# A change to a kernel

A Trainium2 kernel in raw Bass. Each change is traced through the code before it is run; then its result is given, and at the end why.

## The inputs

From the reference program:

~~~python
D_MODEL = 1024
BATCH = 1
SEQ = 512
DEPTH = 2
DEC_BATCH = 8
DEC_SEQ = 8
PAST_LEN = 2048
PAGE_SIZE = 128
D_MIX = D_MODEL
RET_HEADS = 4
RET_DK = D_MIX // 2 // RET_HEADS
RET_DV = RET_DK
RET_WIDTH = RET_HEADS * RET_DV
RET_CHUNK = 128
MLA_HEADS = 4
MLA_NOPE = 128
MLA_ROPE = 64
MLA_DV = (D_MIX - RET_WIDTH) // MLA_HEADS
MLA_WIDTH = MLA_HEADS * MLA_DV
Q_RANK = 384
KV_RANK = 256
MLA_SCALE = (MLA_NOPE + MLA_ROPE) ** -0.5
ATTN_BLOCK = 128
ROPE_BASE = 10000.0
EPS = 1e-6
GN_EPS = 1e-5
NEG_INF = -1e30
IN_COLS = 2 * RET_HEADS * RET_DK + 2 * RET_WIDTH + Q_RANK + KV_RANK + MLA_ROPE + MLA_WIDTH
kernel_name = "hymba_retention_mla_decode_step"
_drawn_inputs = setup_inputs
def setup_inputs(seed: int = 0) -> dict:
    key = jax.random.key(seed)
    ks = jax.random.split(key, 24)
    f32 = jnp.float32
    n_pages = PAST_LEN // PAGE_SIZE
    n_used = DEC_BATCH * n_pages
    n_pool = n_used + n_used // 4
    def nrm(k, shape, scale):
        return jax.random.normal(k, shape, f32) * scale
    def gain(k, n):
        return 1.0 + 0.02 * jax.random.normal(k, (DEPTH, n), f32)
    page_table = jax.random.permutation(ks[0], n_pool)[:n_used].reshape(DEC_BATCH, n_pages).astype(jnp.int32)
    return {
        "x_prompt": nrm(ks[1], (BATCH, SEQ, D_MODEL), 1.0),
        "x_sample": nrm(ks[2], (DEC_BATCH, DEC_SEQ, D_MODEL), 1.0),
        "cache_ckv": nrm(ks[3], (DEPTH, n_pool, PAGE_SIZE, KV_RANK), 1.0),
        "cache_kpe": nrm(ks[4], (DEPTH, n_pool, PAGE_SIZE, MLA_ROPE), 1.0),
        "state_ret": nrm(ks[5], (DEPTH, DEC_BATCH, RET_HEADS, RET_DK, RET_DV), 0.5),
        "page_table": page_table,
        "norm_w": gain(ks[6], D_MODEL),
        "w_in": nrm(ks[7], (DEPTH, D_MODEL, IN_COLS), D_MODEL ** -0.5),
        "q_a_norm_w": gain(ks[8], Q_RANK),
        "w_qb": nrm(ks[9], (DEPTH, Q_RANK, MLA_HEADS * (MLA_NOPE + MLA_ROPE)), Q_RANK ** -0.5),
        "qn_w": gain(ks[10], MLA_NOPE),
        "qp_w": gain(ks[11], MLA_ROPE),
        "kv_a_norm_w": gain(ks[12], KV_RANK),
        "kp_w": gain(ks[13], MLA_ROPE),
        "w_kb": nrm(ks[14], (DEPTH, KV_RANK, MLA_HEADS * MLA_NOPE), KV_RANK ** -0.5),
        "kn_w": gain(ks[15], MLA_NOPE),
        "w_vb": nrm(ks[16], (DEPTH, KV_RANK, MLA_HEADS * MLA_DV), KV_RANK ** -0.5),
        "ret_gn_w": gain(ks[17], RET_WIDTH),
        "w_out": nrm(ks[18], (DEPTH, D_MIX, D_MODEL), D_MIX ** -0.5),
    }
def setup_inputs(seed=0):
    import zlib
    import numpy as np
    out = dict(_drawn_inputs(seed))
    spreads = {}
    factors = {'cache_ckv': 2.788,
     'cache_kpe': 5.388,
     'q_a_norm_w': 8.0,
     'qn_w': 8.0,
     'qp_w': 8.0,
     'kv_a_norm_w': 2.865,
     'kp_w': 2.754,
     'kn_w': 8.0,
     'ret_gn_w': 4.887}
    for name, (base, spread) in spreads.items():
        noise = np.random.default_rng([zlib.crc32(name.encode()), seed]).standard_normal(out[name].shape)
        drawn = base * np.exp(spread * noise) if base else spread * noise
        out[name] = __import__('jax').numpy.asarray(drawn.astype(out[name].dtype))
    for name, factor in factors.items():
        out[name] = (out[name] * factor).astype(out[name].dtype)
    return out
~~~

## The kernel

This version passes the check below. Parts that the changes do not touch are left out, as marked.

~~~python
import numpy as np
import concourse.bass as bass
from concourse import mybir
from concourse.alu_op_type import AluOpType as ALU
FP32 = mybir.dt.float32
FP32R = mybir.dt.float32r
INT32 = mybir.dt.int32
ACT = mybir.ActivationFunctionType
AX = mybir.AxisListType
P = 128
DEPTH, D, SEQ = 2, 1024, 512
NB, NT = 8, 8
PAGE, NPAGE, POOL = 128, 16, 160
H, DK = 4, 128
ROPE, QR, KVR = 64, 384, 256
TILES = SEQ // P + 1
S_TILE = TILES - 1
ST = NB * NT
TOK = SEQ + ST
DC = D // P
KC = KVR // P
QC = QR // P
HW = H * DK
# ... lines 24 to 34 left out
PAIRS = NPAGE // 2
HALF = NPAGE // 2
QUARTERS = 4
QPAGES = NPAGE // QUARTERS
KT = NPAGE + 1
HQ = H * NT
# ... lines 41 to 44 left out
def constants():
# ... lines 46 to 64 left out
    step_mask = np.zeros((P, ST))
# ... lines 66 to 76 left out
    at, place_of, cols = 0, {}, []
# ... lines 78 to 84 left out
def build(nc, x_prompt, x_sample, cache_ckv, cache_kpe, state_ret, page_table, norm_w, w_in, q_a_norm_w,
# ... lines 86 to 100 left out
    ident, ones, neg_half = const_view("ident"), const_view("ones"), const_view("neg_half")
# ... lines 102 to 133 left out
    KP_AT = S0_AT - 4 * NPAGE * ROPE
    HT_AT = END - 2 * 4 * DC * SEQ
    at = [HT_AT]
    hT_lo = place("hT_lo", [P, DC, SEQ], FP32R, at)
    hT_hi = place("hT_hi", [P, DC, SEQ], FP32R, at)
    at = [A0]
# ... lines 140 to 144 left out
    for par in range(2):
# ... lines 146 to 151 left out
    at = [NORM_AT]
# ... lines 153 to 159 left out
    at = [A0]
# ... lines 161 to 202 left out
    S = place("S", [P, H, DK], FP32, at)
# ... lines 204 to 221 left out
    at = [QT_AT]
# ... lines 223 to 225 left out
    at = [D0]
    assert NPAGE * KVR <= H * NB * DK
    ckv = [nc.alloc_sbuf_tensor_at("ckv0", [P, NPAGE, KVR], FP32, offset=S0_AT),
           place("ckv1", [P, NPAGE, KVR], FP32, at)]
    kp = [nc.alloc_sbuf_tensor_at("kp0", [P, NPAGE, ROPE], FP32, offset=KP_AT),
# ... lines 231 to 240 left out
    at = [W1_AT]
    cT_hi = place("cT_hi", [P, 2, 2 * KC, P], FP32R, at)
    cT_lo = place("cT_lo", [P, 2, 2 * KC, P], FP32R, at)
    ksq = place("ksq", [P, 2, 2, HQ + HW], FP32, at)
    nope = place("nope", [P, 2, NPAGE, HQ], FP32, at)
    rot = place("rot", [P, 2, NPAGE, HQ], FP32, at)
    kpT = place("kpT", [P, 2, P], FP32, at)
    assert at[0] <= W_END, (at[0], W_END)
    at = [W_END]
# ... lines 250 to 253 left out
    ps = nc.alloc_psum_tensor("ps", [P, 8, 512], FP32)
# ... lines 255 to 260 left out
    NBLK = H * S_TILE
# ... lines 262 to 269 left out
    LAST_TILES = (0, 1, 2, S_TILE, 3)
    def nth(g, t, L):
# ... lines 272 to 277 stand in the diff
    N_PAIR = NB * PAIRS
    W_PAR = (None, 1, 0)
# ... lines 280 to 290 left out
    page_in = [sem(f"page_in{k}") for k in range(2 * QUARTERS)]
# ... lines 292 to 320 left out
    sc_ps, sc_max, p_ok, pT_ps, pT_kept, po_ps, po_ok = (sem(n) for n in
        ("attn_scores_in_psum", "attn_max_ready", "attn_probs_ready", "attn_probs_turned",
         "attn_probs_kept", "attn_out_in_psum", "attn_y_ready"))
    c_turned, c_hi_ok, c_lo_ok, kp_turned, kpT_ok, kk_ps, kk_sq, kk_kept, kk_ss, kk_rs = (sem(n) for n in
        ("page_latents_turned", "page_hi_kept", "page_lo_kept", "page_kpe_turned", "page_kpe_kept",
         "page_keys_in_psum", "page_keys_squared", "page_scores_kept", "page_keys_summed", "page_inv_root"))
    qs_ok, rp_ps, rp_kept, ds_ok, m1_ok, m1_turned, m2_ok, mb_ps, sh_ok, pr_ok = (sem(n) for n in
# ... lines 328 to 336 left out
    running_sems = [out_done, state_out, wsmall_in, xold_in, wout0_in, wout1_in, w_hi_ok, w_lo_ok,
                    c_turned, c_hi_ok, c_lo_ok, kp_turned, kpT_ok, kk_ps, kk_sq, kk_kept, kk_ss, kk_rs,
                    qs_ok, rp_ps, rp_kept, ds_ok, m1_ok, m1_turned, m2_ok, mb_ps, sh_ok, pr_ok,
                    den_ok, den_ps, pv_ps, pv_all, on_ok, ot_ps, pv_ok, dy_ps,
                    y_ready, y_turned, y_hi, y_lo, out_ps, x_new, out_s_moved] + raw_in + page_in
    OUTS = 8
    X_OUTS = 6
# ... lines 344 to 349 stand in the diff
    def _(sp):
        yp_t = y_prompt[0].rearrange("(t p) d -> p t d", p=P)
# ... lines 352 to 381 left out
        for L in range(DEPTH):
# ... lines 383 to 416 left out
            def load_seq(seq, b, wait, quarters=range(QUARTERS)):
                for k in quarters:
                    numbers = [load_page(seq, b, k * QPAGES + n) for n in range(QPAGES)]
                    if wait is not None:
                        sp.wait_ge(pv_ps, (wait + L * NB) * QUARTERS + (k + 1))
                    for n, v in enumerate(numbers):
                        sp.dma_start(kp[b][:, k * QPAGES + n, :], kpe_rows[bass.ds(v, 1), :, :]
                                     .rearrange("l p k -> (l p) k")).then_inc(page_in[QUARTERS * b + k], 16)
                        sp.dma_start(ckv[b][:, k * QPAGES + n, :], ckv_rows[bass.ds(v, 1), :, :]
                                     .rearrange("l p k -> (l p) k")).then_inc(page_in[QUARTERS * b + k], 16)
# ... lines 427 to 435 left out
            sp.wait_ge(po_ok, NBLK)
# ... lines 437 to 487 left out
    def _(pe):
# ... lines 489 to 511 left out
        for L in range(DEPTH):
# ... lines 513 to 557 left out
            def latents(t):
# ... lines 559 to 570 left out
            def v_project(t):
# ... lines 572 to 581 left out
            def q_project(t):
# ... lines 583 to 593 left out
            def k_project(t):
# ... lines 595 to 604 left out
            def k_turn(t):
                pe.wait_ge(k_ok, t + 1)
                for h in range(H):
                    m = pe.transpose(ps[:, 2, h * P:(h + 1) * P], kn[:, h, :], ident)
                m.then_inc(k_turned, 1)
            def q_turn(t):
                n = rows(t)
                pe.wait_ge(q_ok, t + 1)
                if t >= 1:
                    pe.wait_ge(pT_kept, TURN_AFTER[t] + 1)
                for h in range(H):
                    m = pe.transpose(ps[:, 5, h * P:h * P + n], qn[0:n, h, :], ident[0:n, 0:n])
                m.then_inc(q_turned, 1)
            def qp_turn(t):
# ... lines 619 to 635 left out
            def absorb():
# ... lines 637 to 655 left out
            def ret_turn(k):
# ... lines 657 to 670 left out
            def ret_scores(k):
                n = rows(mix_tile(k))
                pe.wait_ge(r_kept, k + 1)
                for h in range(H):
                    m = pe.matmul(ps[0:n, 6, h * P:h * P + n], qkT[:, H + h, 0:n], qkT[:, h, 0:n],
                                  start=True, stop=True)
                m.then_inc(a_ps, 1)
# ... lines 678 to 687 left out
            def step_update(h):
# ... lines 689 to 697 left out
            def ret_out(k):
# ... lines 699 to 720 left out
            def scores(n):
# ... lines 722 to 729 left out
                if n >= 2:
                    pe.wait_ge(po_ok, n - 1)
                keys = (i + 1) * P
# ... lines 733 to 735 left out
            def turn_probs(n):
# ... lines 737 to 746 left out
            def attend(n):
# ... lines 748 to 755 left out
            S1 = L * NB
            def first_pages():
                pe.wait_ge(page_in[0], (1 + L * (NB // 2)) * (2 * QPAGES * 16))
                pe.wait_ge(s_ok, S_TILE)
                for j in range(2):
                    for c in range(KC):
                        m = pe.transpose(ps[:, 6, (2 * j + c) * P:(2 * j + c + 1) * P],
                                         ckv[0][:, j, c * P:(c + 1) * P], ident)
                m.then_inc(c_turned, 1)
            def first_rotary_keys():
                pe.wait_ge(r_norm, TILES)
                pe.transpose(ps[:, 7, 0:P], kp[0][:, 0:2, :].rearrange("p n k -> p (n k)"), ident)\
                    .then_inc(kp_turned, 1)
            pe.wait_ge(wsmall_in, 16 * SMALL * (L + 1))
            latents(0)
            turn_wkb()
            ret_turn(0)
            q_project(0)
            v_project(0)
# ... lines 775 to 892 stand in the diff
                    pe.wait_ge(qs_ok, seq + 1)
                pe.wait_ge(c_lo_ok, n + 1)
                for j in tiles:
                    if not (first and q == 0):
                        pe.wait_ge(kk_kept, n * 2 + (j - 1))
                    elif j == 1:
                        pe.wait_ge(po_ok, NBLK)
                    for c in range(KC):
                        a = (cT_hi[:, par, 2 * j + c, :], cT_lo[:, par, 2 * j + c, :])
# ... lines 902 to 904 left out
                                m = pe.matmul(ps[:, 1 + 2 * j + side, 0:CUT], x, w[:, c, w0:w0 + CUT],
                                              start=c == 0 and k == 0, stop=c == KC - 1 and k == 2)
# ... lines 907 to 916 stand in the diff
            def tail_max_turn(s):
                pe.wait_ge(m1_ok, s + 1)
                pe.transpose(ps[:, 7, O_MT:O_MT + P], m1[:, :], ident).then_inc(m1_turned, 1)
# ... lines 920 to 923 left out
            def tail_attend(s, b):
                pe.wait_ge(pr_ok, s + 1)
                for n in range(NPAGE):
                    g = n % GROUPS
                    m = pe.matmul(ps[g * HQ:(g + 1) * HQ, 7, O_PV:O_PV + KVR], Pr[:, b, n, :], ckv[b][:, n, :],
                                  start=n < GROUPS, stop=False)
                    if n % QPAGES == QPAGES - 1:
# ... lines 931 to 945 left out
                    m = pe.matmul(ps[:, 7, o:o + HQ], on_s[:, c * P:(c + 1) * P], fold, start=True, stop=True)
                m.then_inc(ot_ps, 1)
# ... lines 948 to 964 stand in the diff
                        if q == 4:
                            tail_attend(seq - 1, 1 - b)
                        if q == 5:
                            tail_den(seq - 1)
                        if q == 6:
                            tail_turn(seq - 1)
            def y_turn(t):
                n = rows(t)
                if t == S_TILE:
                    pe.wait_ge(y_ready, L + 1)
# ... lines 975 to 983 stand in the diff
                    for c in range(4):
                        m = pe.transpose(ps[:, Y_BANKS[half], c * P:c * P + n], zc(t, c0 + c * P, P), ident[0:n, 0:n])
# ... lines 986 to 994 left out
            def out_begin(g, t):
                if g == 0:
                    if t == 0:
                        pe.wait_ge(w_lo_ok, N_W * L + 4 * (NG + 1))
                    pe.wait_ge(y_lo, N_Y * L + 2 * (t + 1))
# ... lines 1000 to 1008 stand in the diff
                    pe.wait_ge(x_new, N_OUT * L + NTH[g - 1, t])
# ... lines 1010 to 1027 left out
            last = S1 + NB - 1
# ... lines 1029 to 1061 left out
    def _(act):
        def keep_hi(t, banks, turned, n0, kept, scale, halves=range(2)):
            n = rows(t)
            for half in halves:
# ... lines 1066 to 1068 left out
                act.activation(hT_s[:, cs, 0:ST] if t == S_TILE else hT_hi[:, cs, t * P:t * P + n],
                               ps[:, banks[u % len(banks)], :].rearrange("p (c n) -> p c n", c=4)[:, :, 0:n],
                               ACT.Copy, scale=scale).then_inc(kept, 1)
        act.wait_ge(cleared, 1)
        act.activation(stat[:, 47:48], stat[:, 47:48], ACT.Copy)
        for L in range(DEPTH):
# ... lines 1075 to 1167 left out
            def tanh(t):
                n = rows(t)
                act.wait_ge(lat_ok, TILES)
                act.wait_ge(z_kept, (NG - 1) * TILES + t + 1)
                if t >= 2:
                    act.wait_ge(gate_ok, t - 1)
                act.activation(gate[0:n, t % 2, :], zc(t, C_GA, HW), ACT.Tanh, scale=0.5).then_inc(gate_tanh, 1)
            def keep_latents(t):
# ... lines 1176 to 1180 left out
                act.activation(ql_hi[:, t % 2, :, 0:n],
                               ps[:, 1, 0:QC * P].rearrange("p (c n) -> p c n", c=QC)[:, :, 0:n],
                               ACT.Copy).then_inc(lat_kept, 1)
                act.activation(cl_hi[:, t % 2, :, 0:n],
                               ps[:, 0, 0:KC * P].rearrange("p (c n) -> p c n", c=KC)[:, :, 0:n],
                               ACT.Copy).then_inc(lat_kept, 1)
                act.activation(kpeT[0:ROPE, t * P:t * P + n], ps[0:ROPE, 0, KC * P:KC * P + n], ACT.Copy)\
                    .then_inc(lat_kept, 1)
            def keep_v(t):
                act.wait_ge(v_ps, t + 1)
                act.activation(V[:, t, :], ps[:, 2, :], ACT.Copy).then_inc(v_kept, 1)
            def square_q(t):
                n = rows(t)
                act.wait_ge(q_ps, t + 1)
                if t >= 1:
                    act.wait_ge(q_ss, t)
                act.activation(qsq[0:n, :, :].rearrange("p h k -> p (h k)").rearrange("p (b n) -> p b n", b=2),
                               ps[0:n, 0:2, 0:384], ACT.Square).then_inc(q_sq, 1)
            def square_k(t):
                n = rows(t)
                act.wait_ge(k_ps, t + 1)
                if t >= 1:
                    act.wait_ge(k_ss, t)
                act.activation(ksq_p[0:n, :, :], ps[0:n, 2, :].rearrange("p (h k) -> p h k", h=H), ACT.Square)\
                    .then_inc(k_sq, 1)
            def keep_k(t):
                act.wait_ge(k_turned, t + 1)
                act.activation(knT[:, :, t * P:(t + 1) * P],
                               ps[:, 2, :].rearrange("p (h n) -> p h n", h=H), ACT.Copy).then_inc(k_kept, 1)
            def keep_q(t):
                n = rows(t)
                act.wait_ge(q_turned, t + 1)
                if t >= 2:
                    act.wait_ge(sc_ps, H * (t - 1))
                act.activation(qnT[:, t % 2, :, 0:n],
                               ps[:, 5, :].rearrange("p (h n) -> p h n", h=H)[:, :, 0:n],
                               ACT.Copy, scale=qkn_w[:, 0:1]).then_inc(q_kept, 1)
            def keep_qp(t):
# ... lines 1219 to 1227 left out
                else:
                    if t >= 2:
                        act.wait_ge(sc_ps, H * (t - 1))
                    act.activation(qpT[0:ROPE, t % 2, :, 0:n], src, ACT.Copy).then_inc(qp_kept, 1)
            def keep_absorbed():
                act.wait_ge(absorb_ps, 1)
                for c in range(KC):
                    act.activation(qt32[:, c, :, :, :].rearrange("p b h q -> p h b q"),
                                   ps[:, 2, c * H * ST:(c + 1) * H * ST].rearrange("p (h b q) -> p h b q", h=H, b=NB),
                                   ACT.Copy).then_inc(absorb_kept, 1)
# ... lines 1238 to 1241 left out
            def ret_keep(k):
                n = rows(mix_tile(k))
                act.wait_ge(r_turned, k + 1)
                if k >= 1:
                    act.wait_ge(o_ps, k)
                act.activation(qkT[:, :, 0:n], ps[:, 6:8, :].rearrange("p b (h n) -> p (b h) n", h=H)[:, :, 0:n],
                               ACT.Copy).then_inc(r_kept, 1)
            def keep_read():
                act.wait_ge(qs_ps, 1)
                act.activation(read[:, :, :], ps[:, 6:8, :], ACT.Copy).then_inc(qs_kept, 1)
            def step_scale(h):
                act.wait_ge(up_ok, h + 1)
                act.activation(S0[:, h, :, :], S0[:, h, :, :], ACT.Copy, scale=float(np.exp(NT * np.float64(LOG_G[h]))))\
                    .then_inc(up_scaled, 1)
            def probs(n):
# ... lines 1257 to 1264 left out
            def keep_probs(n):
                i = n // H
                act.wait_ge(pT_ps, n + 1)
                if n >= 2:
                    act.wait_ge(po_ps, n - 1)
                act.activation(prT[:, n % 2, 0:(i + 1) * P], ps[:, 5, 0:(i + 1) * P], ACT.Copy).then_inc(pT_kept, 1)
            S1 = L * NB
            def first_pages_hi():
                act.wait_ge(c_turned, S1 * PAIRS + 1)
                act.activation(cT_hi[:, 0, :, :].rearrange("p a n -> p (a n)"), ps[:, 6, :], ACT.Copy)\
                    .then_inc(c_hi_ok, 1)
            def keep_first_rotary_keys():
# ... lines 1277 to 1319 stand in the diff
            keep_probs(4)
# ... lines 1321 to 1363 stand in the diff
            def keep_pair(n, q, first):
# ... lines 1365 to 1375 stand in the diff
                    act.wait_ge(kk_ss, n - 1)
                for j in range(2):
                    act.wait_ge(kk_ps, n * 2 + (j + 1))
                    act.activation(ksq[:, q % 2, j, :].rearrange("p (s c) -> p s c", s=2),
                                   ps[:, 1 + 2 * j:3 + 2 * j, 0:CUT], ACT.Square).then_inc(kk_sq, 1)
# ... lines 1381 to 1387 stand in the diff
                act.activation(Pr[:, b, :, :], Ssc[:, b, :, :], ACT.Exp).then_inc(pr_ok, 1)
            def split_out(g, chunks=range(4)):
                n = OG[g + 1] - OG[g]
                for k in chunks:
# ... lines 1392 to 1402 left out
                    act.activation(dst[:, 2 * k:2 * k + 2, 0:n], src, ACT.Copy).then_inc(w_hi_ok, 1)
            def move_out(g, L):
# ... lines 1405 to 1408 left out
                act.activation(out_s[:, 0:n_cols], ps[ST:P, BANK[S_TILE], 0:n_cols], ACT.Copy).then_inc(out_s_moved, 1)
            def keep_y_hi(t):
                keep_hi(t, Y_BANKS, y_turned, N_Y * L, y_hi, 0.5)
            def sequence(seq, b, first, last):
                for q in range(PAIRS):
# ... lines 1414 to 1416 left out
                    if q == 0 and not first:
                        act.wait_ge(ds_ok, seq * 2 - 1)
# ... lines 1419 to 1431 left out
            last = S1 + NB - 1
# ... lines 1433 to 1445 left out
    def _(dve):
# ... lines 1447 to 1463 left out
        for L in range(DEPTH):
# ... lines 1465 to 1579 left out
            half = ROPE // 2
            def latents(t):
# ... lines 1582 to 1602 left out
            def latents_lo(t):
                n = rows(t)
                dve.wait_ge(lat_kept, 3 * t + 1)
                dve.tensor_tensor(ql_lo(t)[:, :, 0:n], ps[:, 1, 0:QC * P].rearrange("p (c n) -> p c n", c=QC)[:, :, 0:n],
                                  ql_hi[:, t % 2, :, 0:n].bitcast(FP32), ALU.subtract)
                dve.wait_ge(lat_kept, 3 * t + 3)
                dve.tensor_tensor(cl_lo[:, t % 2, :, 0:n], ps[:, 0, 0:KC * P].rearrange("p (c n) -> p c n", c=KC)[:, :, 0:n],
                                  cl_hi[:, t % 2, :, 0:n].bitcast(FP32), ALU.subtract).then_inc(lat_lo, 1)
# ... lines 1611 to 1617 left out
            def sum_k(t):
                dve.wait_ge(k_sq, t + 1)
                dve.tensor_reduce(stat[0:rows(t), 32:36], ksq_p[0:rows(t), :, :], AX.X, ALU.add).then_inc(k_ss, 1)
            def scale_qp(t):
# ... lines 1622 to 1631 left out
            def scale_qn(t):
# ... lines 1633 to 1642 left out
            def scale_k(t):
                dve.wait_ge(k_rs, t + 1)
                if t >= 1:
                    dve.wait_ge(k_turned, t)
                dve.tensor_tensor(kn[:, :, :], ps[:, 2, :].rearrange("p (h k) -> p h k", h=H),
                                  rstat[:, 32:36].rearrange("p (h o) -> p h o", o=1).to_broadcast((P, H, DK)),
                                  ALU.mult).then_inc(k_ok, 1)
            def gates(t):
                n = rows(t)
                dve.wait_ge(gate_tanh, t + 1)
                dve.scalar_tensor_tensor(out=zc(t, C_GA, HW), in0=gate[0:n, t % 2, :],
                                         scalar=1.0, in1=zc(t, C_GA, HW), op0=ALU.add, op1=ALU.mult)
                dve.drain()
                dve.sem_inc(gate_ok, 1)
# ... lines 1657 to 1674 left out
            def ret_mask(k):
# ... lines 1676 to 1684 left out
            def ret_stats(k):
# ... lines 1686 to 1694 left out
            def ret_state(k):
# ... lines 1696 to 1704 left out
            def ret_norm(k):
# ... lines 1706 to 1718 left out
            def attn_max(n):
                i = n // H
                dve.wait_ge(sc_ps, n + 1)
                diag = ps[:, 3 + n % 2, i * P:(i + 1) * P]
                dve.tensor_tensor(diag, diag, const_view("future"), ALU.add)
                dve.drain()
                dve.tensor_reduce(mx[:, n, 1:2], ps[:, 3 + n % 2, 0:(i + 1) * P], AX.X, ALU.max, negate=True)\
                    .then_inc(sc_max, 1)
            def attn_out(n):
                i, h = divmod(n, H)
                dve.wait_ge(po_ps, n + 1)
                dve.reciprocal(mx[:, n, 3:4], mx[:, n, 2:3])
                dve.drain()
                y = z[:, i, C_GA + h * DK:C_GA + (h + 1) * DK]
                dve.scalar_tensor_tensor(out=y, in0=ps[:, 3 + n % 2, 0:DK], scalar=mx[:, n, 3:4], in1=y,
                                         op0=ALU.mult, op1=ALU.mult).then_inc(po_ok, 1)
            S1 = L * NB
# ... lines 1736 to 1742 left out
            def first_queries():
                dve.drain()
                beside_w(S1, 0)
            def first_pages_lo():
                dve.wait_ge(c_hi_ok, S1 * PAIRS + 1)
                dve.tensor_tensor(cT_lo[:, 0, :, :].rearrange("p a n -> p (a n)"), ps[:, 6, :],
                                  cT_hi[:, 0, :, :].rearrange("p a n -> p (a n)").bitcast(FP32),
                                  ALU.subtract).then_inc(c_lo_ok, 1)
            def clear():
                dve.memset(am[ST:P, :, 0:ST], 0.0)
                dve.memset(c_new[ST:P, :], 0.0)
# ... lines 1754 to 1851 stand in the diff
            dve.memset(m1[:, HQ:P], 0.0)
            dve.memset(mdiag[:, :], 0.0)
            dve.drain()
# ... lines 1855 to 1862 stand in the diff
                hs, k = divmod(q, PAIRS // 2)
                c0 = HQ * (1 - b)
# ... lines 1865 to 1867 left out
            def half_scores(s, b, hs):
                dve.wait_ge(rp_kept, s * PAIRS + (hs + 1) * (PAIRS // 2))
                dve.wait_ge(kk_rs, s * PAIRS + (hs + 1) * (PAIRS // 2))
                half = slice(hs * HALF, (hs + 1) * HALF)
                dve.tensor_tensor(Tn[:, :, :].rearrange("p n (h q) -> p n h q", h=H),
                                  nope[:, b, half, :].rearrange("p n (h q) -> p n h q", h=H),
# ... lines 1874 to 1876 left out
                dve.tensor_tensor(Ssc[:, b, half, :], rot[:, b, half, :], Tn[:, :, :], ALU.add).then_inc(ds_ok, 1)
# ... lines 1878 to 1884 left out
            def tail_diag(s):
# ... lines 1886 to 1888 left out
                dve.tensor_scalar(mdiag[0:HQ, :], ident[0:HQ, 0:HQ], m2[:, 0:1], None, ALU.mult).then_inc(m2_ok, 1)
# ... lines 1890 to 1971 left out
            last = S1 + NB - 1
# ... lines 1973 to 2003 left out
    def _(pool):
# ... lines 2005 to 2016 left out
        for L in range(DEPTH):
# ... lines 2018 to 2054 left out
            def qp_root(t):
                n = rows(t)
                pool.wait_ge(q_ss, t + 1)
                inv_root(rstat[0:n, 28:32], stat[0:n, 28:32], pool_tmp[0:n, 28:32], 4, 1.0 / ROPE, EPS, qp_rs, n)
            def qn_root(t):
                n = rows(t)
                pool.wait_ge(q_ss, t + 1)
                inv_root(rstat[0:n, 24:28], stat[0:n, 24:28], pool_tmp[0:n, 24:28], 4, 1.0 / DK, EPS, qn_rs, n)
            def rope_q(t):
                n = rows(t)
                half = ROPE // 2
# ... lines 2066 to 2078 left out
            def k_root(t):
                n = rows(t)
                pool.wait_ge(k_ss, t + 1)
                if t >= 1:
                    pool.wait_ge(k_ok, t)
                inv_root(rstat[0:n, 32:36], stat[0:n, 32:36], pool_tmp[0:n, 32:36], 4, 1.0 / DK, EPS, k_rs, n)
            def ret_root(k):
                n = rows(mix_tile(k))
                pool.wait_ge(r_mean, k + 1)
                if k >= 1:
                    pool.wait_ge(r_norm, k)
                inv_root(rstat[0:n, 40:44], mv[0:n, :, 1], pool_tmp[0:n, 40:44], 4, 1.0, GN_EPS, r_rs, n)
            def ret_y(k):
                t = mix_tile(k)
                pool.wait_ge(r_norm, k + 1)
                pool.tensor_tensor(zc(t, C_GR, HW), zc(t, C_GR, HW), on[0:rows(t), :], ALU.mult).then_inc(y_ret, 1)
            def step_mask(h):
                if h >= 1:
                    pool.wait_ge(up_ps, h)
                v = zc(S_TILE, C_V + h * DK, DK).rearrange("p (o k) -> p o k", o=1)
                own = const_view("own")[0:ST, :].rearrange("p (b o) -> p b o", o=1)
                pool.tensor_tensor(vm[0:ST, :, :], v.to_broadcast((ST, GROUPS, DK)),
                                   own.to_broadcast((ST, GROUPS, DK)), ALU.mult).then_inc(vm_ok, 1)
            def pads():
                pool.memset(qp_s[:, :, :, :, :], 0.0)
                pool.drain()
                pool.memset(qpT[ROPE:P, :, :, :], 0.0)
                pool.memset(kpeT[ROPE:P, :], 0.0)
# ... lines 2107 to 2140 stand in the diff
            k_root(S_TILE)
            ret_root(S_TILE)
            ret_y(S_TILE)
            S1 = L * NB
# ... lines 2145 to 2147 left out
            def pair_norms(n, s, q, first):
                hs, k = divmod(q, PAIRS // 2)
                c = slice(2 * k, 2 * k + 2)
# ... lines 2151 to 2186 left out
~~~

## The check

Each version is built for the chip and then run in the instruction-level simulator with its race detector on. The run must end, and the outputs must be finite and agree with the reference within bounds. A version can fail by a data race, a semaphore race, a deadlock, NaN or inf, wrong values, a read of memory that it has not written, or a refusal by the build. The simulator fills memory that was never written with NaN and refuses most reads of bytes that still belong to an earlier tile.

## Change 1, to the kernel above

~~~diff
--- before.py
+++ after.py
@@ -272,6 +272,10 @@
         if g == 2 and L + 1 == DEPTH:
             return N_OUT - TILES + 1 + LAST_TILES.index(t)
         return NTH[g, t]
+    C_BANKS = (5, 6)
+    KP_BANK = 0
+    ROT_BANK, ROT_COL = 4, (HQ + HW) // 2
+    HALF_P = P // 2
     N_W = 4 * (NG + 3)
     N_RAW = NG + 1
     N_Y = 2 * TILES
@@ -344,6 +348,12 @@
     SMALL = 10
     block_cm = nc.Block()
     block = block_cm.__enter__()
+    def by_half(c, par):
+        return c[:, par, :, :].rearrange("p a (s n) -> p s a n", s=2)
+    def turned_latents(pair):
+        w = 2 * KC * HALF_P
+        return ps[:, C_BANKS[0]:C_BANKS[1] + 1, pair * w:(pair + 1) * w]\
+            .rearrange("p s (a n) -> p s a n", n=HALF_P)
     def zc(t, c0, n):
         return z[0:rows(t), t, c0:c0 + n]
     @block.sync
@@ -775,118 +785,132 @@
             ret_scores(0)
             k_project(0)
             step_read()
+            latents(1)
+            k_turn(0)
+            ret_out(0)
             q_turn(0)
-            latents(1)
-            ret_out(0)
-            k_turn(0)
+            qp_turn(0)
             q_project(1)
-            qp_turn(0)
-            step_update(0)
-            v_project(1)
             scores(0)
             scores(1)
+            step_update(0)
+            turn_probs(0)
+            v_project(1)
+            attend(0)
             step_update(1)
             k_project(1)
-            turn_probs(0)
+            turn_probs(1)
+            latents(2)
+            attend(1)
+            q_turn(1)
             step_update(2)
-            turn_probs(1)
-            attend(0)
-            latents(2)
-            q_turn(1)
-            attend(1)
-            step_update(3)
             scores(2)
             q_project(2)
+            turn_probs(2)
             k_turn(1)
+            scores(3)
+            attend(2)
+            qp_turn(1)
+            step_update(3)
+            scores(4)
+            v_project(2)
             ret_turn(1)
-            scores(3)
-            turn_probs(2)
-            qp_turn(1)
+            turn_probs(3)
+            k_project(2)
+            attend(3)
             ret_scores(1)
-            attend(2)
-            v_project(2)
-            turn_probs(3)
-            scores(4)
-            ret_out(1)
-            attend(3)
-            k_project(2)
             turn_probs(4)
             latents(3)
-            scores(5)
             attend(4)
             q_turn(2)
+            scores(5)
+            ret_out(1)
+            k_turn(2)
+            scores(6)
+            turn_probs(5)
+            qp_turn(2)
             q_project(3)
-            turn_probs(5)
-            scores(6)
-            k_turn(2)
+            v_project(3)
+            attend(5)
+            turn_probs(6)
             ret_turn(2)
-            attend(5)
-            qp_turn(2)
+            scores(7)
+            attend(6)
             ret_scores(2)
-            scores(7)
-            turn_probs(6)
-            v_project(3)
-            ret_out(2)
-            attend(6)
             k_project(3)
             turn_probs(7)
+            scores(8)
+            ret_out(2)
+            attend(7)
+            turn_probs(8)
             latents(S_TILE)
-            scores(8)
-            attend(7)
-            q_project(S_TILE)
-            turn_probs(8)
-            scores(9)
-            ret_turn(3)
+            k_turn(3)
             attend(8)
             q_turn(3)
-            k_turn(3)
+            scores(9)
+            q_project(S_TILE)
+            turn_probs(9)
+            scores(10)
+            qp_turn(3)
+            ret_turn(3)
+            attend(9)
+            k_project(S_TILE)
             ret_scores(3)
-            scores(10)
-            turn_probs(9)
+            scores(11)
+            turn_probs(10)
             ret_out(3)
-            attend(9)
-            qp_turn(3)
-            turn_probs(10)
-            scores(11)
+            turn_probs(11)
             attend(10)
-            k_project(S_TILE)
-            scores(12)
-            turn_probs(11)
-            ret_turn(S_TILE)
+            qp_turn(S_TILE)
             attend(11)
             q_turn(S_TILE)
-            qp_turn(S_TILE)
+            scores(12)
+            absorb()
+            ret_turn(S_TILE)
             scores(13)
+            ret_scores(S_TILE)
             turn_probs(12)
-            absorb()
-            ret_scores(S_TILE)
+            ret_out(S_TILE)
             turn_probs(13)
             attend(12)
-            ret_out(S_TILE)
+            attend(13)
             scores(14)
-            attend(13)
+            scores(15)
             new_scores()
-            scores(15)
             turn_probs(14)
             first_pages()
-            attend(14)
             turn_probs(15)
             first_rotary_keys()
+            attend(14)
             attend(15)
             CUT = (HQ + HW) // 2
-            def turn_pair(n, b, q, use):
-                if q % (QPAGES // 2) == 0:
-                    pe.wait_ge(page_in[QUARTERS * b + q // (QPAGES // 2)],
-                               (use + L * (NB // 2)) * (2 * QPAGES * 16))
-                pe.wait_ge(c_lo_ok, n)
+            def turn_kpe(b, k, pair):
+                p0 = k * QPAGES + 2 * pair
+                return pe.transpose(ps[:, KP_BANK, pair * P:(pair + 1) * P],
+                                    kp[b][:, p0:p0 + 2, :].rearrange("p n k -> p (n k)"), ident)
+            def turn_latents(b, k, pair):
                 for j in range(2):
                     for c in range(KC):
-                        m = pe.transpose(ps[:, 0, (2 * j + c) * P:(2 * j + c + 1) * P],
-                                         ckv[b][:, 2 * q + j, c * P:(c + 1) * P], ident)
-                m.then_inc(c_turned, 1)
+                        at = ((pair * 2 + j) * KC + c) * HALF_P
+                        for half in range(2):
+                            keys = slice(half * HALF_P, (half + 1) * HALF_P)
+                            m = pe.transpose(ps[:, C_BANKS[half], at:at + HALF_P],
+                                             ckv[b][keys, k * QPAGES + 2 * pair + j, c * P:(c + 1) * P],
+                                             ident[keys, keys])
+                return m
+            def turn_second_pair():
+                pe.wait_ge(c_lo_ok, S1 * PAIRS + 1)
+                pe.wait_ge(kpT_ok, S1 * PAIRS + 1)
+                turn_kpe(0, 0, 1).then_inc(kp_turned, 1)
+                turn_latents(0, 0, 1).then_inc(c_turned, 1)
+            def turn_quarter(n, b, k, use):
+                pe.wait_ge(page_in[QUARTERS * b + k], (use + L * (NB // 2)) * (2 * QPAGES * 16))
+                pe.wait_ge(c_lo_ok, n)
                 pe.wait_ge(kpT_ok, n)
-                pe.transpose(ps[:, 5, 0:P], kp[b][:, 2 * q:2 * q + 2, :].rearrange("p n k -> p (n k)"), ident)\
-                    .then_inc(kp_turned, 1)
+                turn_kpe(b, k, 0)
+                turn_kpe(b, k, 1).then_inc(kp_turned, 2)
+                turn_latents(b, k, 0).then_inc(c_turned, 1)
+                turn_latents(b, k, 1).then_inc(c_turned, 1)
             def pair_keys(n, seq, b, q, first, tiles):
                 par = q % 2
                 if q == 0:
@@ -907,10 +931,12 @@
                     m.then_inc(kk_ps, 1)
             def pair_rotary(n, seq, b, q, first):
                 par = q % 2
-                if not (first and q == 0):
+                if first and q == 0:
+                    pe.wait_ge(po_ok, NBLK)
+                else:
                     pe.wait_ge(rp_kept, n)
                 pe.wait_ge(kpT_ok, n + 1)
-                pe.matmul(ps[:, 6, 0:2 * HQ], kpT[:, par, :],
+                pe.matmul(ps[:, ROT_BANK, ROT_COL:ROT_COL + 2 * HQ], kpT[:, par, :],
                           qp_s[:, bass.ds(seq - S1, 1), :, :, :].rearrange("p b j h q -> p (b j h q)"),
                           start=True, stop=True).then_inc(rp_ps, 1)
             O_MT, O_MB, O_PV, O_DEN, O_T = 0, P, P + HQ, P + HQ + KVR, P + HQ + KVR + 1
@@ -948,17 +974,19 @@
             def sequence(seq, b, use, next_use, first, last):
                 for q in range(PAIRS):
                     n = seq * PAIRS + q
-                    if q + 1 < PAIRS:
-                        turn_pair(n + 1, b, q + 1, use)
-                    elif not last:
-                        turn_pair(n + 1, 1 - b, 0, next_use)
+                    if first and q == 0:
+                        turn_second_pair()
+                    if q % 2 and q + 1 < PAIRS:
+                        turn_quarter(n + 1, b, (q + 1) // 2, use)
+                    elif q % 2 and not last:
+                        turn_quarter(n + 1, 1 - b, 0, next_use)
                     if last and q + 1 == PAIRS:
                         y_turn(0)
                     pair_keys(n, seq, b, q, first, (0,))
                     if q == 2 and not first:
                         tail_max_turn(seq - 1)
+                    pair_rotary(n, seq, b, q, first)
                     pair_keys(n, seq, b, q, first, (1,))
-                    pair_rotary(n, seq, b, q, first)
                     if not first:
                         if q == 2:
                             tail_max_spread(seq - 1)
@@ -975,9 +1003,9 @@
                 for half in range(2):
                     u = 2 * t + half
                     if u == 0:
+                        pe.wait_ge(kpT_ok, N_PAIR * (L + 1))
+                    elif u == 1:
                         pe.wait_ge(c_lo_ok, N_PAIR * (L + 1))
-                    elif u == 1:
-                        pe.wait_ge(kpT_ok, N_PAIR * (L + 1))
                     else:
                         pe.wait_ge(y_lo, N_Y * L + u - 1)
                     c0 = C_GA if half else C_GR
@@ -1000,9 +1028,9 @@
                     if t < 2:
                         pe.wait_ge(kk_kept, 2 * N_PAIR * (L + 1) - 1)
                     elif t < S_TILE:
-                        pe.wait_ge(kk_kept, 2 * N_PAIR * (L + 1))
+                        pe.wait_ge(rp_kept, N_PAIR * (L + 1))
                     else:
-                        pe.wait_ge(rp_kept, N_PAIR * (L + 1))
+                        pe.wait_ge(c_lo_ok, N_PAIR * (L + 1))
                 else:
                     if t == 0:
                         pe.wait_ge(w_lo_ok, N_W * L + 4 * (NG + g + 1))
@@ -1277,43 +1305,40 @@
                 act.wait_ge(kp_turned, S1 * PAIRS + 1)
                 act.activation(kpT[:, 0, :], ps[:, 7, 0:P], ACT.Copy).then_inc(kpT_ok, 1)
             act.wait_ge(qkn_ok, 1)
+            tanh(0)
             keep_latents(0)
             keep_wkbT()
-            tanh(0)
             tanh(1)
+            ret_keep(0)
             tanh(2)
-            tanh(3)
-            tanh(S_TILE)
             square_q(0)
-            ret_keep(0)
             keep_v(0)
             square_k(0)
+            tanh(3)
             keep_read()
-            keep_q(0)
             keep_latents(1)
             keep_k(0)
+            tanh(S_TILE)
+            keep_q(0)
+            keep_qp(0)
             square_q(1)
-            keep_qp(0)
-            step_scale(0)
+            probs(0)
+            keep_probs(0)
             keep_v(1)
-            probs(0)
             probs(1)
-            square_k(1)
-            keep_probs(0)
-            step_scale(1)
             keep_probs(1)
             keep_latents(2)
-            step_scale(2)
+            square_k(1)
             keep_q(1)
-            step_scale(3)
             probs(2)
-            square_q(2)
+            keep_probs(2)
             keep_k(1)
-            ret_keep(1)
-            keep_probs(2)
             keep_qp(1)
             probs(3)
+            square_q(2)
+            step_scale(0)
             keep_v(2)
+            ret_keep(1)
             keep_probs(3)
             probs(4)
             square_k(2)
@@ -1321,43 +1346,46 @@
             keep_latents(3)
             keep_q(2)
             probs(5)
+            keep_k(2)
+            keep_qp(2)
+            step_scale(1)
+            keep_probs(5)
             square_q(3)
-            keep_probs(5)
-            keep_k(2)
+            probs(6)
+            keep_probs(6)
             ret_keep(2)
-            probs(6)
-            keep_qp(2)
-            keep_probs(6)
             keep_v(3)
+            step_scale(2)
             probs(7)
+            step_scale(3)
             square_k(3)
             keep_probs(7)
+            probs(8)
+            keep_probs(8)
             keep_latents(S_TILE)
-            probs(8)
+            keep_q(3)
+            probs(9)
+            keep_k(3)
             square_q(S_TILE)
-            keep_probs(8)
+            keep_probs(9)
+            keep_qp(3)
             ret_keep(3)
-            probs(9)
-            keep_q(3)
-            keep_k(3)
-            keep_probs(9)
             probs(10)
-            keep_qp(3)
+            square_k(S_TILE)
             keep_probs(10)
-            square_k(S_TILE)
             probs(11)
             keep_probs(11)
+            keep_qp(S_TILE)
+            keep_q(S_TILE)
+            ret_keep(S_TILE)
             probs(12)
-            ret_keep(S_TILE)
-            keep_q(S_TILE)
-            keep_qp(S_TILE)
+            keep_absorbed()
             keep_probs(12)
             probs(13)
-            keep_absorbed()
             keep_probs(13)
             probs(14)
+            probs(15)
             keep_probs(14)
-            probs(15)
             first_pages_hi()
             keep_probs(15)
             keep_first_rotary_keys()
@@ -1365,11 +1393,10 @@
                 par = q % 2
                 act.wait_ge(c_turned, n + 1)
                 if not first:
-                    act.wait_ge(rp_ps, n - 1)
-                act.activation(cT_hi[:, par, :, :].rearrange("p a n -> p (a n)"), ps[:, 0, :], ACT.Copy)\
-                    .then_inc(c_hi_ok, 1)
+                    act.wait_ge(kk_ps, n * 2 - 2)
+                act.activation(by_half(cT_hi, par), turned_latents(par), ACT.Copy).then_inc(c_hi_ok, 1)
                 act.wait_ge(kp_turned, n + 1)
-                act.activation(kpT[:, par, :], ps[:, 5, 0:P], ACT.Copy).then_inc(kpT_ok, 1)
+                act.activation(kpT[:, par, :], ps[:, KP_BANK, par * P:(par + 1) * P], ACT.Copy).then_inc(kpT_ok, 1)
             def square_pair(n, seq, b, q, first):
                 CUT = (HQ + HW) // 2
                 if not first:
@@ -1381,7 +1408,7 @@
                     src = ps[:, 1 + 2 * j, 0:HQ] if b == 0 else ps[:, 2 + 2 * j, CUT - HQ:CUT]
                     act.activation(nope[:, b, 2 * q + j, :], src, ACT.Copy).then_inc(kk_kept, 1)
                 act.wait_ge(rp_ps, n + 1)
-                act.activation(rot[:, b, 2 * q:2 * q + 2, :].rearrange("p n c -> p (n c)"), ps[:, 6, 0:2 * HQ],
+                act.activation(rot[:, b, 2 * q:2 * q + 2, :].rearrange("p n c -> p (n c)"), ps[:, ROT_BANK, ROT_COL:ROT_COL + 2 * HQ],
                                ACT.Copy).then_inc(rp_kept, 1)
             def tail_exp(s, b):
                 act.wait_ge(sh_ok, s + 1)
@@ -1754,98 +1781,98 @@
                 dve.tensor_copy(c_new[0:ST, :], zc(S_TILE, C_C, KVR))
                 dve.drain()
             latents_lo(0)
+            gates(0)
             clear()
-            gates(0)
             gates(1)
             gates(2)
-            gates(3)
-            gates(S_TILE)
             sum_q(0)
             ret_mask(0)
             scale_qp(0)
+            sum_k(0)
             scale_qn(0)
-            sum_k(0)
             scale_k(0)
+            gates(3)
             latents_lo(1)
             ret_stats(0)
+            gates(S_TILE)
             ret_norm(0)
+            attn_max(0)
             sum_q(1)
             step_add(0)
-            attn_max(0)
             attn_max(1)
             scale_qp(1)
+            scale_qn(1)
             step_add(1)
-            scale_qn(1)
+            attn_out(0)
+            latents_lo(2)
             sum_k(1)
+            attn_max(2)
+            attn_out(1)
+            scale_k(1)
             step_add(2)
-            attn_out(0)
-            attn_out(1)
-            latents_lo(2)
-            scale_k(1)
+            attn_out(2)
+            attn_max(3)
             step_add(3)
-            attn_max(2)
             sum_q(2)
-            attn_max(3)
-            ret_mask(1)
-            attn_out(2)
+            attn_max(4)
             scale_qp(2)
             scale_qn(2)
-            attn_max(4)
-            ret_stats(1)
+            sum_k(2)
             attn_out(3)
-            ret_state(1)
-            sum_k(2)
-            ret_norm(1)
-            latents_lo(3)
+            ret_mask(1)
+            scale_k(2)
             attn_max(5)
             attn_out(4)
-            scale_k(2)
+            latents_lo(3)
+            ret_state(1)
+            ret_stats(1)
+            attn_max(6)
+            ret_norm(1)
+            attn_out(5)
             sum_q(3)
-            attn_max(6)
-            attn_out(5)
+            attn_max(7)
+            attn_out(6)
+            scale_qp(3)
             ret_mask(2)
-            scale_qp(3)
-            attn_max(7)
             scale_qn(3)
+            sum_k(3)
+            attn_max(8)
+            scale_k(3)
             ret_stats(2)
-            attn_out(6)
+            attn_out(7)
+            latents_lo(S_TILE)
+            attn_max(9)
+            attn_out(8)
             ret_state(2)
             ret_norm(2)
-            latents_lo(S_TILE)
-            attn_max(8)
-            sum_k(3)
-            attn_out(7)
-            scale_k(3)
             sum_q(S_TILE)
-            attn_max(9)
-            attn_out(8)
-            ret_mask(3)
+            attn_out(9)
             scale_qp(S_TILE)
             attn_max(10)
+            ret_mask(3)
             scale_qn(S_TILE)
-            attn_out(9)
-            ret_state(3)
+            attn_max(11)
+            sum_k(S_TILE)
             ret_stats(3)
             attn_out(10)
-            attn_max(11)
+            ret_state(3)
             ret_norm(3)
+            attn_out(11)
             attn_max(12)
-            sum_k(S_TILE)
-            attn_out(11)
+            ret_mask(S_TILE)
             attn_max(13)
-            ret_mask(S_TILE)
-            attn_out(12)
             split_absorbed()
             ret_stats(S_TILE)
+            attn_out(12)
+            first_queries()
+            attn_out(13)
             ret_state(S_TILE)
-            attn_out(13)
             attn_max(14)
+            attn_max(15)
             ret_norm(S_TILE)
-            attn_max(15)
             new_scores_out()
+            first_pages_lo()
             attn_out(14)
-            first_queries()
-            first_pages_lo()
             attn_out(15)
             for b in range(2):
                 dve.memset(Ssc[ST:P, b, NPAGE, :], NEG)
@@ -1855,8 +1882,7 @@
             def keep_pair(n, q, first):
                 par = q % 2
                 dve.wait_ge(c_hi_ok, n + 1)
-                dve.tensor_tensor(cT_lo[:, par, :, :].rearrange("p a n -> p (a n)"), ps[:, 0, :],
-                                  cT_hi[:, par, :, :].rearrange("p a n -> p (a n)").bitcast(FP32),
+                dve.tensor_tensor(by_half(cT_lo, par), turned_latents(par), by_half(cT_hi, par).bitcast(FP32),
                                   ALU.subtract).then_inc(c_lo_ok, 1)
             def sum_pair(n, b, q):
                 dve.wait_ge(kk_sq, n * 2 + 2)
@@ -2107,34 +2133,34 @@
                 pool.drain()
                 pool.sem_inc(pads_ok, 1)
             pads()
-            step_mask(0)
             qp_root(0)
             qn_root(0)
+            k_root(0)
             rope_q(0)
-            k_root(0)
             ret_root(0)
-            ret_y(0)
+            step_mask(0)
             step_mask(1)
+            qp_root(1)
             qn_root(1)
-            qp_root(1)
             step_mask(2)
             rope_q(1)
+            ret_y(0)
+            k_root(1)
             step_mask(3)
-            k_root(1)
             qp_root(2)
             qn_root(2)
+            k_root(2)
             rope_q(2)
             ret_root(1)
-            k_root(2)
             ret_y(1)
+            qp_root(3)
             qn_root(3)
-            qp_root(3)
+            k_root(3)
+            ret_root(2)
             rope_q(3)
-            ret_root(2)
+            qp_root(S_TILE)
+            qn_root(S_TILE)
             ret_y(2)
-            k_root(3)
-            qn_root(S_TILE)
-            qp_root(S_TILE)
             rope_q(S_TILE)
             ret_root(3)
             ret_y(3)
~~~

### Trace

1. The diff, hunk by hunk.
- Constants: `C_BANKS = (5, 6)`, `KP_BANK = 0`, `ROT_BANK = 4`, `ROT_COL = (32 + 512) // 2 = 272`, `HALF_P = 64`.
- Views: `by_half` gives `[P, 2, 4, 64]` of `cT_hi`/`cT_lo`; `turned_latents(pair)` is banks 5:7, columns `pair*256:(pair+1)*256`.
- PE prompt calls reordered.
- `turn_pair` is replaced by `turn_kpe`, `turn_latents`, `turn_second_pair` and `turn_quarter` (banks 0, 5, 6; `page_in`, `c_lo_ok`, `kpT_ok`, `c_turned`, `kp_turned`).
- `pair_rotary` moves from bank 6 to bank 4, columns 272:336, with a new wait on `po_ok`.
- PE `sequence` turns a quarter at odd `q`; `pair_rotary` moves ahead of `pair_keys(..., (1,))`.
- `y_turn` swaps two waits; `out_begin` changes two.
- ACT prompt calls reordered; `keep_pair` waits on `kk_ps` instead of `rp_ps` and reads the new views; `square_pair` reads bank 4.
- DVE prompt calls reordered; its `keep_pair` uses the new views.
- Pool calls reordered.

2. Shapes. In `turn_latents`, `at = ((pair*2 + j)*2 + c)*64` runs 0, 64, 128, 192 for pair 0 and 256 to 448 for pair 1, ending at column 512. The input is `[64, 128]`, the output `[128, 64]` fp32, and `ident[keys, keys]` starts on the same partition as the input (0 or 64). The two row tiles write different banks, 5 and 6, as the Trainium skill ("PSUM — Partial Sum Buffer") requires of different row tiles. `by_half` maps (s, a, n) to key `s*64 + n` of chunk `a = 2j + c`, matching the layout `pair_keys` reads. ACT and DVE each take one PSUM input with three free dims. Values and operands are in order.

3. Does a quarter collide with itself on banks 5 and 6? Run `turn_quarter(2, 0, 1, use)` at seq 0, q = 1, n + 1 = 2, L = 0.
- Waits: `page_in[1]`, `c_lo_ok >= 2`, `kpT_ok >= 2`.
- `turn_latents(b, k, 0).then_inc(c_turned, 1)` takes `c_turned` to 3, writing columns 0:256 of both banks.
- `turn_latents(b, k, 1)` follows with no wait: eight transposes into columns 256:512 of the same banks, all 128 partitions, then `c_turned` = 4.
- ACT `keep_pair(2)` waits `c_turned >= 3` and `kk_ps >= 2*2 - 2 = 2`. The PE issued both `kk_ps` increments of pair 0 during q = 0, ahead of this quarter, and matmuls complete in program order. Both waits are therefore met once pair 0 of the quarter is turned.
- ACT then reads `turned_latents(0)`: banks 5:7, columns 0:256.
Nothing printed makes that read wait for `c_turned >= 4`. Earlier ACT work could supply the order: `square_pair(1)` waits on `kk_ps >= 3`, which would if it ran first, but the ACT `sequence` order is left out. The dependency can be tested: PE `pair_keys(1)` comes after the quarter, so if ACT ran `square_pair(1)` before `keep_pair(2)`, the read would follow both pairs.

4. Which ACT order do the printed lines imply? `keep_pair(n)` originally waited `rp_ps >= n - 1`, the rotary of pair n - 2, and now `kk_ps >= 2n - 2`, the keys of pair n - 2. If `square_pair(n-1)`, with its waits `kk_ps >= 2n` and `rp_ps >= n`, ran first, both waits would be redundant. They point to `keep_pair(n+1)` running ahead of `square_pair(n)`. Under that order the ACT instructions before `keep_pair(2)` are `keep_pair(1)` and `square_pair(0)`, whose waits (`kk_ps >= 2`, `rp_ps >= 1`, `c_turned >= 2`, `kp_turned >= 2`) are all met before the quarter starts. The ACT read of columns 0:256 is then unordered with the PE writes to columns 256:512 of banks 5 and 6. The bytes are disjoint, but the Trainium skill ("PSUM — Partial Sum Buffer") states that two engines on the same bank and quadrant collide even on disjoint columns. This repeats at every quarter.

5. Bank 4, a second shared bank. `pair_keys` tile j = 1 writes `ps[:, 1 + 2*j + side, 0:CUT]`, banks 3 and 4, columns 0:272. The rotary product now sits in bank 4, columns 272:336. PE order: keys j = 0, rotary, keys j = 1.
- Rotary(n) waits `rp_kept >= n`, which ACT raises after its squares and copies of pair n - 1 from bank 4 have been issued; each of those was on the same queue earlier. Keys j = 1 waits `kk_kept >= 2n`.
- ACT reads the rotary after waiting `kk_ps >= 2n + 2` for j = 1, so both PE writes are complete.
- `start=True` of keys clears bits, not data, so columns 272:336 survive.
- For the first pair, `po_ok >= NBLK` covers `attn_out(15)` reading bank `3 + 15 % 2 = 4`.
That chain of waits closes bank 4.

6. The `kpT` overwrite. The removed wait `rp_ps >= n - 1` guarded `kpT[:, par]` against rotary(n - 2). With rotary now issued before keys j = 1, `kk_ps >= 2n - 2` fires after rotary(n - 2) on the PE, in program order. For n = 2: `kk_ps >= 2` is keys(0, j = 1), after rotary(0). Covered by the reorder.

7. Bank 0. `turn_kpe` twice, one increment of 2 on the last; ACT reads after `kp_turned >= n + 1`, jumping 2 to 4, so both are written. The next quarter waits `kpT_ok >= n`. `turn_second_pair` adds 1 after `first_rotary_keys`' 1. Totals per layer: `c_turned` 1 + 1 + 31×2 = 64 = `N_PAIR`; `kp_turned` likewise 64. A wait for 3 is met only by the jump to 4, from a single increment.

8. `turn_second_pair` writes bank 5, last read by `keep_probs(15)`. It waits `kpT_ok >= 1`, raised by `keep_first_rotary_keys`, which follows `keep_probs(15)` on ACT. Bank 6 is guarded by `c_lo_ok >= 1`. Its page data is in quarter 0, awaited in `first_pages`.

9. Prompt reorder, end section. PE `first_pages` waits `s_ok >= S_TILE`; DVE `first_pages_lo` now precedes `attn_out(14)` and needs `c_hi_ok`. ACT `first_pages_hi` follows `keep_probs(14)`, which needs `po_ps >= 13` and `turn_probs(14)`, both before `first_pages` on PE. No cycle arises there. `new_scores`, `step_add` and `absorb` bodies are left out. `step_scale(h)` moves later and waits only on `up_ok`. DVE `gates(0)` now precedes `clear()` and needs `tanh(0)`, first on ACT, which waits on earlier-phase semaphores only.

10. Tail waits. `y_turn` u = 0 waits `kpT_ok` (bank 0), u = 1 waits `c_lo_ok` (bank 5), consistent with the swapped banks; `Y_BANKS` and `BANK` are left out.

11. Weighing. The shapes, counts and banks 0 and 4 close. The open fault is steps 3 and 4: `c_turned` is raised after pair 0, releasing ACT, then DVE, onto banks 5 and 6 while the PE still writes pair 1 into them. It is first met at seq 0, q = 1, and depends on the ACT order inferred from the waits. A deadlock in the reordered prompt lists is possible but none was found. The forecast is a PSUM bank conflict reported as a data race.

Verdict before the run: it fails with a data race (chance of passing: 40 in 100).

### Result

The version failed with a data race.

~~~text
PsumBankConflict: PSUM bank conflict (core 0): Activation READ(ps) and the earlier PE WRITE(ps) both use PSUM bank 5, partitions 0-31, and nothing orders them: the earlier instruction is PE instruction #1511 and engine Activation is only synchronized with PE instructions through #1504.
Prior Instruction I-6600 :  PE Matmult out=[dt.float32@ps_set+3008:[[4096, 128], [1, 64]]] in=[dt.float32@cst_51_set:[[1883, 64], [1, 64]], dt.float32@ckv0_127_set+1920:[[4096, 64], [1, 128]]] start_tensor_calc=True stop_tensor_calc=True is_transpose=True tile_size=(64, 128) tile_position=(0, 0) 
Current Instruction I-12714 : ACT Activation wait:S[page_keys_in_psum]>=2 out=[dt.float32r@cT_hi_139_set:[[1024, 128], [64, 2], [128, 4], [1, 64]]] in=[dt.float32@ps_set+2560:[[4096, 128], [512, 2], [1, 256]], 0, 1, 0] func=ActivationFunctionType.Copy  update:S[page_hi_kept]++1
~~~

## Trying a fix

Steps 3 and 4 found it: PE #1511 writes bank 5 column 448, pair 1; `c_turned` released ACT at #1504, pair 0's end. The repair can release both pairs together. Likewise, ACT's odd `keep_pair` must wait for DVE's reads of the preceding pair in banks 5 and 6.

~~~diff
--- before.py
+++ after.py
@@ -910,6 +910,6 @@
                 turn_kpe(b, k, 0)
                 turn_kpe(b, k, 1).then_inc(kp_turned, 2)
-                turn_latents(b, k, 0).then_inc(c_turned, 1)
-                turn_latents(b, k, 1).then_inc(c_turned, 1)
+                turn_latents(b, k, 0)
+                turn_latents(b, k, 1).then_inc(c_turned, 2)
             def pair_keys(n, seq, b, q, first, tiles):
                 par = q % 2
@@ -1395,4 +1395,6 @@
                 if not first:
                     act.wait_ge(kk_ps, n * 2 - 2)
+                if par:
+                    act.wait_ge(c_lo_ok, n)
                 act.activation(by_half(cT_hi, par), turned_latents(par), ACT.Copy).then_inc(c_hi_ok, 1)
                 act.wait_ge(kp_turned, n + 1)
~~~

`c_turned` now rises by 2 after the quarter's last transpose, so ACT and DVE enter banks 5 and 6 only after all sixteen; totals stay equal. The `c_lo_ok` wait restores an order that `turn_pair` used to give through `c_turned`, so a new cycle is unlikely. The remaining risk is a later fault in the output phase or the second layer, whose bank lists are left out. Chance of passing: 77 in 100.

The patched version passed the check.

The run confirms that the patched version passes, in the simulator only; it was not run on a chip. The patch cures the fault by adding real order on banks 5 and 6. It gives up two overlaps: ACT's copy and DVE's subtraction of a quarter's first pair beside the PE's turning of the second, and ACT's copy of the second beside DVE's subtraction of the first. Releasing both pairs together is one way to make the first order; a wait of the PE for the readers of the first pair before it turns the second would be another, and it was not run. No run tested the first hunk without the second, and the `sequence` lines of ACT and DVE are left out, so the need for the second hunk rests on the printed waits and the bank rule, not on a run.

## Why change 1 failed

The Trainium skill ("PSUM — Partial Sum Buffer") gives the rule: two engines on one bank × quadrant collide even on disjoint columns, two readers included. Where the two accesses overlap in time, the chip raises `PSUM_COLLISION` and the colliding read mostly gets wrong data.

Before the change, each `turn_pair` waited `c_lo_ok >= n` and filled bank 0 under one increment. That kept the PE out until DVE had read the preceding pair, and, through `c_turned`, ordered ACT's next read after DVE's.

The trace in hindsight. Steps 3 and 4 decided the case. Step 4 inferred the ACT order from the waits, since those `sequence` lines are left out; the message agrees with that inference. Steps 9 and 10 rested on left-out bodies, `Y_BANKS` and `BANK`. The patched version keeps the reordered lists, which settles the deadlock doubt in the simulator. The trace did not consider ACT `keep_pair(n)` at odd `par` against DVE `keep_pair(n - 1)` on the same banks.

To carry over. When two results are packed into different columns of the same PSUM banks, check that each reader is ordered against the PE's writes to the other columns in the same quadrants: either its release comes after those writes, or those writes wait for the reader. Check also that ACT and DVE readers of the different columns in the same quadrants are ordered with each other.
